# A change to a kernel

A Trainium2 kernel in raw Bass for eight cores. Each change is traced through the code before it is run; then its result is given, and at the end why.

## The inputs

From the reference program:

~~~python
D_MODEL = 2048
BATCH = 4
SEQ = 2048
DEPTH = 1
N_META = 16
S5_WIDTH = 1024
S5_GROUP = 16
S5_GROUPS = S5_WIDTH // S5_GROUP
S5_STATE = 64
N_DIR = 2
CONV_WIDTH = 1024
CONV_K = 3
FFN_HIDDEN = ((math.ceil(8 * D_MODEL / 3) + 255) // 256) * 256
IN_COLS = S5_WIDTH + 3 * CONV_WIDTH + 2 * D_MODEL
RMS_EPS = 1e-6
DT_MIN = 1e-3
DT_MAX = 1e-1
LAM_RE_MAX = -1e-4
kernel_name = 'hybrid_s5_shortconv_gated_encoder_block'
def setup_inputs(seed: int = 0) -> dict:
    key = jax.random.key(seed)
    ks = jax.random.split(key, 32)
    f32 = jnp.float32
    G, P, Q = S5_GROUPS, S5_STATE, S5_GROUP
    def nrm(k, shape, scale):
        return jax.random.normal(k, shape, f32) * scale
    x = nrm(ks[0], (BATCH, SEQ, D_MODEL), 1.0)
    meta = nrm(ks[1], (N_META, D_MODEL), 1.0)
    g_mix_pre = 1.0 + nrm(ks[2], (DEPTH, D_MODEL), 0.02)
    g_mix_post = 1.0 + nrm(ks[3], (DEPTH, D_MODEL), 0.02)
    g_ffn_pre = 1.0 + nrm(ks[4], (DEPTH, D_MODEL), 0.02)
    g_ffn_post = 1.0 + nrm(ks[5], (DEPTH, D_MODEL), 0.02)
    w_in = nrm(ks[6], (DEPTH, D_MODEL, IN_COLS), D_MODEL ** -0.5)
    gate_b = nrm(ks[7], (DEPTH, 2 * D_MODEL), 0.01)
    n_idx = jnp.arange(P, dtype=f32)
    lam_re = -0.5 + nrm(ks[8], (DEPTH, N_DIR, G, P), 0.01)
    lam_im = math.pi * n_idx + nrm(ks[9], (DEPTH, N_DIR, G, P), 0.01)
    log_dt = jax.random.uniform(ks[10], (DEPTH, N_DIR, G), f32,
                                math.log(DT_MIN), math.log(DT_MAX))
    b_re = nrm(ks[11], (DEPTH, N_DIR, G, P, Q), (2.0 * Q) ** -0.5)
    b_im = nrm(ks[12], (DEPTH, N_DIR, G, P, Q), (2.0 * Q) ** -0.5)
    c_re = nrm(ks[13], (DEPTH, N_DIR, G, Q, P), (2.0 * P) ** -0.5)
    c_im = nrm(ks[14], (DEPTH, N_DIR, G, Q, P), (2.0 * P) ** -0.5)
    d_skip = nrm(ks[15], (DEPTH, S5_WIDTH), 1.0)
    w_glu = nrm(ks[16], (DEPTH, S5_WIDTH, S5_WIDTH), S5_WIDTH ** -0.5)
    b_glu = nrm(ks[17], (DEPTH, S5_WIDTH), 0.01)
    w_s_up = nrm(ks[18], (DEPTH, S5_WIDTH, D_MODEL), S5_WIDTH ** -0.5)
    conv_w = nrm(ks[19], (DEPTH, CONV_K, CONV_WIDTH), CONV_K ** -0.5)
    conv_b = nrm(ks[20], (DEPTH, CONV_WIDTH), 0.01)
    w_c_up = nrm(ks[21], (DEPTH, CONV_WIDTH, D_MODEL), CONV_WIDTH ** -0.5)
    w_o = nrm(ks[22], (DEPTH, D_MODEL, D_MODEL), D_MODEL ** -0.5)
    w_ffn_in = nrm(ks[23], (DEPTH, D_MODEL, 2 * FFN_HIDDEN), D_MODEL ** -0.5)
    w_ffn_out = nrm(ks[24], (DEPTH, FFN_HIDDEN, D_MODEL), FFN_HIDDEN ** -0.5)
    return {'x': x, 'meta': meta, 'g_mix_pre': g_mix_pre, 'g_mix_post': g_mix_post,
            'g_ffn_pre': g_ffn_pre, 'g_ffn_post': g_ffn_post, 'w_in': w_in, 'gate_b': gate_b,
            'lam_re': lam_re, 'lam_im': lam_im, 'log_dt': log_dt, 'b_re': b_re, 'b_im': b_im,
            'c_re': c_re, 'c_im': c_im, 'd_skip': d_skip, 'w_glu': w_glu, 'b_glu': b_glu,
            'w_s_up': w_s_up, 'conv_w': conv_w, 'conv_b': conv_b, 'w_c_up': w_c_up,
            'w_o': w_o, 'w_ffn_in': w_ffn_in, 'w_ffn_out': w_ffn_out}
~~~

## The kernel

This version passes the check below. Parts that the changes do not touch are left out, as marked.

~~~python
import math
from contextlib import ExitStack
import numpy as np
import ml_dtypes
import concourse.bass as bass
import concourse.mybir as mybir
from concourse.ap import AP
from concourse.bass_utils import run_bass_kernel_spmd
F32 = mybir.dt.float32
BF16 = mybir.dt.bfloat16
I32 = mybir.dt.int32
ALU = mybir.AluOpType
AF = mybir.ActivationFunctionType
D = 2048
NTOK = 1024
NROW = 2080
NCH = 260
FFN = 5632
NFC = FFN // 128
TWO_PI = 2.0 * math.pi
SIN_S = 1.0 - 1e-5
NCORES = 8
LO = 16512
HI = 229376
NPOS = (130, 258)
EARLY = (1, 3, 5, 7, 9, 11)
TABLE_SET = {AF.Sqrt: "sqrt", AF.Exp: "exp", AF.Gelu_apprx_tanh: "gelu", AF.Sin: "silu", AF.Tanh: "silu", AF.Silu: "silu"}
def mk(v, dims, off=0):
    return AP(v.tensor, v.offset + off, [list(v.ap[0])] + [list(d) for d in dims])
class Op:
    def __init__(self, idx, eng, fns, cost, deps, prio, dma, slot, table, lag):
        self.idx, self.eng, self.fns, self.cost, self.deps = idx, eng, fns, cost, deps
        self.prio, self.dma, self.slot, self.table, self.lag = prio, dma, slot, table, lag
        self.is_output = False
class Sched:
    ENG = ("pe", "act", "dve", "pool", "sp")
    DMA_RATE = 330e3
    BASE = {"A": 0, "S": 100000, "M": 300000}
    BASE_D = {"pe": 200000, "act": 50000, "dve": 50000, "pool": 50000, "sp": 50000}
    def __init__(self, nc, stack):
        self.nc, self.stack = nc, stack
        self.eng = {"pe": nc.tensor, "act": nc.scalar, "dve": nc.vector, "pool": nc.gpsimd, "sp": nc.sync}
        self.ops = []
        self.last_w, self.readers, self.seen = {}, {}, set()
        self.inherit, self.touch, self.tiles = {}, {}, []
        self.stream = "A"
        self.sub = None
    def tile(self, name, shape, dtype, addr):
        nbytes = int(np.prod(shape[1:])) * (2 if dtype == BF16 else 4)
        lo, hi = addr, addr + nbytes
        assert LO + hi <= HI, ("SBUF overflow", name, hi)
        assert name not in self.touch, name
        self.inherit[name] = [n for (n, a, b) in self.tiles if a < hi and lo < b]
        self.touch[name] = set()
        self.tiles.append((name, lo, hi))
        return self.nc.alloc_sbuf_tensor_at(name, list(shape), dtype, offset=LO + addr)
    def add(self, eng, fns, cost, reads, writes, dma=None, slot=None, table=None, lag=0.0, early=0):
        idx = len(self.ops)
        deps = set()
        for k in list(reads) + list(writes):
            tn = k[0] if isinstance(k, tuple) else k
            if k not in self.seen:
# ... lines 63 to 81 left out
        for k in writes:
            self.last_w[k] = idx
            self.readers[k] = []
        base = self.BASE_D[eng] if self.stream == "D" else self.BASE[self.stream]
        prio = ((base + self.sub if self.sub is not None else base) - early, idx)
        self.ops.append(Op(idx, eng, fns, cost, deps, prio, dma, slot, table, lag))
        return self.ops[-1]
    def order(self):
        n = len(self.ops)
        users = [[] for _ in range(n)]
        left = [0] * n
        for o in self.ops:
            left[o.idx] = len(o.deps)
            for d in o.deps:
                users[d].append(o.idx)
# ... lines 97 to 106 left out
        self.start_at = at
        while len(out) < n:
            best = None
            for e in self.ENG:
                if not ready[e]:
                    continue
                t = max(free[e], min(at[i] for i in ready[e]))
                i = min((i for i in ready[e] if at[i] <= t + 1e-9), key=lambda i: self.ops[i].prio)
                if best is None or t < best[0]:
                    best = (t, i, e)
# ... lines 117 to 140 left out
    def emit(self):
        seq = self.order()
        sem = {e: self.stack.enter_context(self.nc.semaphore("s_" + e)) for e in self.ENG}
# ... lines 144 to 147 left out
        def wait(e, src, val):
            if src == e and e == "pe":
                return
            if src not in cnt:
                val = dcnt[src]
            if known[e].get(src, 0) >= val:
                return
            known[e][src] = val
            self.eng[e].wait_ge(sem[src] if src in cnt else dsem[src], val)
        for i in seq:
# ... lines 158 to 165 left out
            if o.dma is not None:
                if o.slot not in dsem:
                    dsem[o.slot] = self.stack.enter_context(self.nc.semaphore("d_" + o.slot))
# ... lines 169 to 178 left out
        for o in self.ops:
            if o.is_output:
                wait("sp", o.slot, 16)
        self.n_sems = len(dsem) + len(cnt)
    def dma(self, q, out, in_, nbytes, slot, reads=(), writes=(), is_output=False, lag=0.0):
        o = self.add(q, [lambda e: e.dma_start(out=out, in_=in_)], 1.0 if q == "pool" else 0.4, reads, writes, dma=nbytes, slot=slot, lag=lag)
        o.is_output = is_output
    def mms(self, items, reads, writes, lag=0.0):
        def one(o, l, r, st, sp):
            return lambda e: e.matmul(o, lhsT=l, rhs=r, start=st, stop=sp)
        fns = [one(*it[:5]) for it in items]
        self.add("pe", fns, sum(max(0.06, it[5] / 2400.0 + 0.0025) for it in items), reads, writes, lag=lag)
    def transposes(self, items, reads, writes, early=100000):
        def one(o, i, idn):
            return lambda e: e.transpose(out=o, in_=i, identity=idn)
        self.add("pe", [one(*it) for it in items], 0.08 * len(items), reads, writes, early=early)
    def act(self, out, in_, func, n, reads, writes, bias=0.0, scale=1.0, accum=None):
        ap = (not isinstance(bias, float)) + (not isinstance(scale, float))
        cost = 0.19 + 0.09 * ap + n / 1200.0 + (0.19 if accum is not None else 0.0)
        kw = {} if accum is None else {"accum_out": accum}
        if func == AF.Copy and isinstance(scale, float) and scale == 1.0:
            fn = lambda e: e.copy(out=out, in_=in_)
        elif isinstance(bias, float) and bias == 0.0:
            fn = lambda e: e.activation(out=out, in_=in_, func=func, scale=scale, **kw)
        else:
            fn = lambda e: e.activation(out=out, in_=in_, func=func, bias=bias, scale=scale, **kw)
        self.add("act", [fn], cost, reads, writes, table=TABLE_SET.get(func))
    def tt(self, out, a, b, op, n, reads, writes, f=1.0):
        self.add("dve", [lambda e: e.tensor_tensor(out=out, in0=a, in1=b, op=op)], (n * f + 151) / 960.0, reads, writes)
    def stt(self, out, in0, scalar, in1, op0, op1, n, reads, writes):
        self.add("dve", [lambda e: e.scalar_tensor_tensor(out=out, in0=in0, scalar=scalar, in1=in1, op0=op0, op1=op1)],
                 (n + 151) / 960.0, reads, writes)
    def ts(self, out, in0, s1, s2, op0, op1, n, reads, writes, f=0.5):
        if s2 is None:
            fn = lambda e: e.tensor_scalar(out=out, in0=in0, scalar1=s1, scalar2=None, op0=op0)
        else:
            fn = lambda e: e.tensor_scalar(out=out, in0=in0, scalar1=s1, scalar2=s2, op0=op0, op1=op1)
        self.add("dve", [fn], (n * f + 151) / 960.0, reads, writes)
    def scan(self, out, d0, d1, n, reads, writes):
        self.add("dve", [lambda e: e.tensor_tensor_scan(out=out, data0=d0, data1=d1, initial=0.0, op0=ALU.mult, op1=ALU.add)],
                 (2 * n + 151) / 960.0, reads, writes)
    def copy(self, out, in_, n, reads, writes, f=1.0):
        self.add("dve", [lambda e: e.tensor_copy(out=out, in_=in_)], (n * f + 151) / 960.0, reads, writes)
    def memset(self, out, val, reads, writes):
        self.add("dve", [lambda e: e.memset(out, val)], 0.07, reads, writes)
    def recip(self, out, in_, reads, writes):
        self.add("dve", [lambda e: e.reciprocal(out=out, in_=in_)], 0.17, reads, writes)
    def rsum(self, out, in_, reads, writes):
        self.add("dve", [lambda e: e.tensor_reduce(out=out, in_=in_, axis=mybir.AxisListType.X, op=ALU.add)], 0.17, reads, writes)
def build_nc():
    nc = bass.Bass("TRN2", target_bir_lowering=False)
    with ExitStack() as stack:
        S = Sched(nc, stack)
        _program(nc, S)
        S.emit()
    print("model", round(S.model_end, 1), "us,", S.n_sems, "semaphores")
    return nc
def _program(nc, S):
    def din(name, shape, dt=F32):
        return nc.dram_tensor(name, list(shape), dt, kind="ExternalInput").ap()
    def scratch(name, shape, dt):
        return nc.dram_tensor(name, list(shape), dt, kind="Internal").ap()
    xseq = din("xseq", [NROW, D])
    lam_d = din("lam", [128, 192])
    pB_d = din("pB", [8, 128, 512])
    vecs_d = din("vecs", [128, 136])
    cf_d = din("cf", [128, 1412])
    cb_d = din("cb", [128, 448], BF16)
    gains_d = din("gains", [4, 128, D])
    w_in = din("w_in", [64, 128, 16 * 128])
    w_glu = din("w_glu", [128, 8 * 1024])
    w_s_up = din("w_s_up", [16, 128, 8 * 128])
    w_c_up = din("w_c_up", [16, 128, 8 * 128])
    w_o = din("w_o", [4, 128, 16 * 512])
    w_fi = din("w_ffn_in", [88, 128, 16 * 128])
    w_fo = din("w_ffn_out", [16, 128, 11 * 512])
    out_d = nc.dram_tensor("out", [NTOK, D], F32, kind="ExternalOutput").ap()
    u_d = scratch("u_d", [2, 8, 128, 8 * 130], BF16)
    g_d = scratch("g_d", [8, 128, 8 * 128], BF16)
    yc_d = scratch("yc_d", [16, 128, NTOK], F32)
    gs_d = scratch("gs_d", [16, 128, NTOK], F32)
    hs_d = scratch("hs_d", [NTOK, D], F32)
    ps = [nc.alloc_psum_tensor("ps%d" % i, [128, 512], F32) for i in range(8)]
    pools = {"s": [0, 1, 2, 3], "d": [4, 5, 6, 7], "all": list(range(8))}
    rr = {"s": 0, "d": 0, "all": 0}
    def bank(p):
        i = pools[p][rr[p] % len(pools[p])]
        rr[p] += 1
        return ps[i], ("ps", i)
    def flat(ap):
        n = len(ap.ap) - 1
        names = "abcdef"[:n]
        return ap.rearrange("p " + " ".join(names) + " -> p (" + " ".join(names) + ")")
    cb = S.tile("cb", [128, 448], BF16, 0)
    kpos = S.tile("kpos", [128, 260], F32, 896)
    vecs = S.tile("vecs", [128, 136], F32, 1952)
    hb = S.tile("hb", [128, 40], F32, 2496)
    small = S.tile("small", [128, 64], F32, 2656)
    identb = cb[:, 0:128]
    I2b = cb[:, 128:192]
    masks = (cb[:, 192:320], cb[:, 320:448])
    V_GB, V_BGLU, V_CW, V_CB, V_DSK = 0, 32, 40, 64, 72
    hT = S.tile("hT", [128, 16, 1026], BF16, 3072)
    XIN = [S.tile("xin%d" % i, [128, D], F32, 35904 + 8192 * i) for i in range(3)]
    gpre = S.tile("gpre", [128, D], F32, 60480)
    XS = [S.tile("xs%d" % i, [128, D], BF16, 68672 + 4096 * i) for i in range(2)]
    wus = S.tile("wus", [128, 8, 16, 128], BF16, 76864)
    hTf = S.tile("hTf", [128, 16, 512], BF16, 109632)
    ubuf = S.tile("ubuf", [128, 8, 8, 130], BF16, 126016)
    uedge = S.tile("uedge", [128, 8, 32], BF16, 142656)
    hTe = S.tile("hTe", [128, 16, 32], BF16, 143168)
    tiles = [("own", t) for t in range(4)] + [("edge", 0)] + [("own", t) for t in range(4, 8)] + [("far", t) for t in range(8)]
    def load_x(i):
        kind, t = tiles[i]
        xb, key = XIN[i % 3], ("xin%d" % (i % 3),)
        slot = "xin%d" % (i % 3)
        if kind == "edge":
            S.dma("sp", xb[0:16, :], xseq[0:16, :], 131072, slot, writes=[key + (0,)])
            S.dma("sp", xb[16:32, :], xseq[NROW - 16:NROW, :], 131072, slot, writes=[key + (1,)])
        else:
            r0 = 16 + 128 * t + (1024 if kind == "far" else 0)
            S.dma("sp", xb[:], xseq[r0:r0 + 128, :], 1048576, slot, writes=[key + (0,), key + (1,)])
    expo = S.tile("expo", [128, 18 * 64], F32, 159808)
    lam = S.tile("lam_s", [128, 192], F32, 207552)
    for i in range(3):
        load_x(i)
        if i == 0:
            S.dma("sp", cb[:], cb_d, 114688, "cb", writes=["cb"])
            S.dma("sp", gpre[:], gains_d[0], 1048576, "gpre", writes=["gpre"])
            S.dma("sp", lam[:], lam_d, 98304, "lam", writes=["lam_s"])
            S.dma("sp", expo[:], cf_d[:, 0:1152], 589824, "expo", writes=["expo"])
            S.dma("sp", vecs[:], vecs_d, 69632, "vecs", writes=["vecs"])
            S.dma("sp", kpos[:], cf_d[:, 1152:1412], 133120, "kpos", writes=["kpos"])
    for m in range(8):
        S.dma("pool", flat(wus[:, m, :, :]), w_in[m], 1048576, "wus%d" % m, writes=[("wus", m)])
    def norm(i):
        kind, t = tiles[i]
        P = 32 if kind == "edge" else 128
        xb, xk = XIN[i % 3], [("xin%d" % (i % 3), 0), ("xin%d" % (i % 3), 1)]
        xs, sk = XS[i % 2], ("xs%d" % (i % 2),)
        sc, ck = small[0:P, i:i + 1], ("small", i)
        S.act(xs[0:P, :], xb[0:P, :], AF.Square, D, xk, [sk, ck], accum=sc)
        S.act(sc, sc, AF.Sqrt, 1, [ck], [ck], bias=1e-6, scale=1.0 / D)
        S.recip(sc, sc, [ck], [ck])
        S.stt(xs[0:P, :], xb[0:P, :], sc, gpre[0:P, :], ALU.mult, ALU.mult, D, xk + [ck, "gpre"], [sk])
    def trans(i):
        kind, t = tiles[i]
        xs, sk = XS[i % 2], ("xs%d" % (i % 2),)
        if kind == "edge":
            pb, pk = bank("d")
            pv = pb[:, 0:256].bitcast(BF16)
            S.transposes([(pv[:, k * 32:(k + 1) * 32], xs[0:32, k * 128:(k + 1) * 128], identb[0:32, 0:32]) for k in range(16)],
                         [sk, "cb"], [pk])
            S.copy(hTe[:], pv.rearrange("p (a b) -> p a b", a=16), 512, [pk], ["hTe"])
            S.copy(hT[:, :, 1024:1025], hTe[:, :, 15:16], 16, ["hTe"], [("hT", 8)])
            return
        for h in range(2):
            pb, pk = bank("d")
            pv = pb[:].bitcast(BF16)
            S.transposes([(pv[:, k * 128:(k + 1) * 128], xs[:, (8 * h + k) * 128:(8 * h + k + 1) * 128], identb) for k in range(8)],
                         [sk, "cb"], [pk])
            src = pv.rearrange("p (a b) -> p a b", a=8)
            if kind == "own":
                dst, dk = hT[:, 8 * h:8 * h + 8, 128 * t:128 * t + 128], ("hT", t)
            else:
                dst, dk = hTf[:, 8 * h:8 * h + 8, 128 * (t % 4):128 * (t % 4) + 128], ("hTf", t % 4)
            if h == 0:
                S.act(dst, src, AF.Copy, 1024, [pk], [dk + (h,)])
            else:
                S.copy(dst, src, 1024, [pk], [dk + (h,)], f=0.5)
        if kind == "far" and t == 0:
            S.copy(hT[:, :, 1025:1026], hTf[:, :, 0:1], 16, [("hTf", 0, 0), ("hTf", 0, 1)], [("hT", 9)])
    def uproj(src, keys, blk, far):
        off = 0 if far else 2
        for m in range(8):
            pb, pk = bank("d")
            S.mms([(pb[:, 0:512], wus[:, m, k, :], src[:, k, :], k == 0, k == 15, 512) for k in range(16)],
                  [("wus", m)] + keys, [pk])
            S.act(ubuf[:, m, 4 * blk:4 * blk + 4, off:off + 128], pb[:].rearrange("p (j n) -> p j n", j=4), AF.Copy, 512,
                  [pk], [("ubuf", m, blk)])
            if blk == 1:
                uout(m, far)
    def uout(m, far):
        S.dma("act", u_d[far, m], flat(ubuf[:, m, :, :]), 266240, "uo%d" % (m % 4), reads=[("ubuf", m, 0), ("ubuf", m, 1), ("ubuf", m, 2)],
              writes=[("u_d", m, far)])
    def uedge_copy(far):
        src = mk(uedge[:], [[32, 8], [1, 8], [8, 2]], off=16 * far)
        dst = mk(ubuf[:], [[1040, 8], [130, 8], [1, 2]], off=128 * far)
        S.copy(dst, src, 128, ["uedge"], [("ubuf", m, 2) for m in range(8)])
    norm(0)
    for i in range(len(tiles)):
        if i + 1 < len(tiles):
            norm(i + 1)
        if i + 3 < len(tiles):
            load_x(i + 3)
        trans(i)
        if i in (3, 8):
            blk = 0 if i == 3 else 1
            uproj(hT[:, :, 512 * blk:512 * blk + 512], [("hT", t, h) for t in range(4 * blk, 4 * blk + 4) for h in range(2)], blk, 0)
        if i == 4:
            pb, pk = bank("d")
            for m in range(8):
                S.mms([(pb[:, 32 * m:32 * m + 32], wus[:, m, k, :], hTe[:, k, :], k == 0, k == 15, 32) for k in range(16)],
                      [("wus", m), "hTe"], [pk])
            S.copy(flat(uedge[:]), pb[:, 0:256], 256, [pk], ["uedge"])
            uedge_copy(0)
        if i == 8:
            uedge_copy(1)
        if i in (12, 16):
            uproj(hTf[:, :, :], [("hTf", t, h) for t in range(4) for h in range(2)], (i - 12) // 4, 1)
    S.stream = "S"
    tbK = S.tile("tbK", [128, 2, 18 * 64], F32, 146496)
    wtab = S.tile("wtab", [128, 2, 8 * 64], F32, 155712)
    sm = S.tile("sm", [128, 16, 64], F32, 208320)
    TT = [S.tile("tt%d" % i, [128, 18 * 64], F32, 172672 + 4608 * i) for i in range(6)]
    qi = S.tile("qi", [128, 18 * 64], I32, 172672 + 4608 * 6)
    halfpi = small[:, 63:64]
    S.memset(halfpi, math.pi / 2, [], [("small", 63)])
    LRE, LIM, LDT = lam[:, 0:64], lam[:, 64:128], lam[:, 128:192]
    (s_lr, s_dt, s_ldt, s_th, s_zr, s_zi, s_den, s_t1, s_t2, s_t3, s_rho, s_phi) = range(12)
    def sv(i):
        return sm[:, i, :]
    def sk(i):
        return ("sm", i)
    NT = 18 * 64
    def range_reduce(r, x, q, n, keys):
        rk, xk, qk = keys
        S.ts(q, x, 1.0 / TWO_PI, None, ALU.mult, None, n, [xk], [qk])
        S.stt(r, q, -TWO_PI, x, ALU.mult, ALU.add, n, [qk, xk], [rk])
    S.ts(sv(s_lr), LRE, -1e-4, None, ALU.min, None, 64, ["lam_s"], [sk(s_lr)])
    S.act(sv(s_dt), LDT, AF.Exp, 64, ["lam_s"], [sk(s_dt)])
    S.tt(sv(s_ldt), sv(s_lr), sv(s_dt), ALU.mult, 64, [sk(s_lr), sk(s_dt)], [sk(s_ldt)])
    S.tt(sv(s_th), LIM, sv(s_dt), ALU.mult, 64, ["lam_s", sk(s_dt)], [sk(s_th)])
    v3 = lambda t: t.rearrange("p (m n) -> p m n", m=18)
    bc18 = lambda v: mk(v, [[0, 18], [1, 64]])
    ARG, EE, SS, CC, T1, T2 = [t[:] for t in TT]
    K_ = ["tt%d" % i for i in range(6)]
# ... lines 416 to 419 left out
    S.act(SS, T1, AF.Sin, NT, [K_[4]], [K_[2]], scale=SIN_S)
    S.act(T2, T1, AF.Abs, NT, [K_[4]], [K_[5]])
    S.act(CC, T2, AF.Sin, NT, [K_[5], ("small", 63)], [K_[3]], bias=halfpi, scale=-SIN_S)
    ARE, AIM = tbK[:, 0, :], tbK[:, 1, :]
# ... lines 424 to 429 left out
    S.tt(sv(s_den), sv(s_t1), sv(s_t2), ALU.add, 64, [sk(s_t1), sk(s_t2)], [sk(s_den)])
    S.recip(sv(s_den), sv(s_den), [sk(s_den)], [sk(s_den)])
    S.ts(sv(s_t3), are1, -1.0, None, ALU.add, None, 64, [kr], [sk(s_t3)])
    S.tt(sv(s_t1), sv(s_t3), sv(s_lr), ALU.mult, 64, [sk(s_t3), sk(s_lr)], [sk(s_t1)])
    S.tt(sv(s_t2), aim1, LIM, ALU.mult, 64, [ki, "lam_s"], [sk(s_t2)])
    S.tt(sv(s_zr), sv(s_t1), sv(s_t2), ALU.add, 64, [sk(s_t1), sk(s_t2)], [sk(s_zr)])
    S.tt(sv(s_zr), sv(s_zr), sv(s_den), ALU.mult, 64, [sk(s_zr), sk(s_den)], [sk(s_zr)])
    S.tt(sv(s_t1), aim1, sv(s_lr), ALU.mult, 64, [ki, sk(s_lr)], [sk(s_t1)])
    S.tt(sv(s_t2), sv(s_t3), LIM, ALU.mult, 64, [sk(s_t3), "lam_s"], [sk(s_t2)])
    S.tt(sv(s_zi), sv(s_t1), sv(s_t2), ALU.subtract, 64, [sk(s_t1), sk(s_t2)], [sk(s_zi)])
    S.tt(sv(s_zi), sv(s_zi), sv(s_den), ALU.mult, 64, [sk(s_zi), sk(s_den)], [sk(s_zi)])
    z8 = lambda i: mk(sv(i), [[0, 8], [1, 64]])
    m8 = lambda v: v.rearrange("p (m n) -> p m n", m=8)
    anr, ani = m8(ARE[:, 512:1024]), m8(AIM[:, 512:1024])
    t1v, t2v = m8(T1[:, 0:512]), m8(T2[:, 0:512])
    WR, WI = wtab[:, 0, :], wtab[:, 1, :]
    S.tt(t1v, anr, z8(s_zr), ALU.mult, 512, [kr, sk(s_zr)], [K_[4]])
    S.tt(t2v, ani, z8(s_zi), ALU.mult, 512, [ki, sk(s_zi)], [K_[5]])
    S.tt(m8(WR), t1v, t2v, ALU.subtract, 512, [K_[4], K_[5]], [("wtab", 0)])
    S.tt(t1v, anr, z8(s_zi), ALU.mult, 512, [kr, sk(s_zi)], [K_[4]])
    S.tt(t2v, ani, z8(s_zr), ALU.mult, 512, [ki, sk(s_zr)], [K_[5]])
    S.tt(m8(WI), t1v, t2v, ALU.add, 512, [K_[4], K_[5]], [("wtab", 1)])
    S.act(sv(s_rho), EE[:, 1024:1088], AF.Copy, 64, [K_[1]], [sk(s_rho)])
    S.ts(sv(s_t1), sv(s_th), 8.0, 2 * TWO_PI, ALU.mult, ALU.add, 64, [sk(s_th)], [sk(s_t1)])
    range_reduce(sv(s_phi), sv(s_t1), qi[:, 0:64], 64, (sk(s_phi), sk(s_t1), "qi"))
    S.ts(hb[:], vecs[:, 0:40], 0.5, None, ALU.mult, None, 40, ["vecs"], ["hb"])
    PT = S.tile("ptmp", [128, 2, 1024], F32, 159808)
    Wt = S.tile("Wt", [128, 2, 8, 128], BF16, 168000)
    M1 = [S.tile("M1_%d" % i, [128, 2, 8, 128], BF16, 172672 + 4096 * i) for i in range(2)]
    Mst = [S.tile("Mst%d" % i, [128, 2, 2, 4, 128], BF16, 180864 + 4096 * i) for i in range(2)]
    Vst = [S.tile("Vst%d" % i, [128, 2, 2, 4, 128], BF16, 189056 + 4096 * i) for i in range(2)]
    tA = S.tile("trA", [128, 1032], F32, 197248)
    tB = S.tile("trB", [128, 1032], I32, 201376)
    pB = S.tile("pB", [128, 4, 128], F32, 205504)
    def prep1(b):
        p = b % 2
        S.dma("sp", flat(pB[:]), pB_d[b], 262144, "pB", writes=["pB"])
        cc = lambda i: mk(pB[:, i, :], [[16, 8], [0, 8], [1, 16]])
        aa = lambda v: mk(v, [[1, 8], [64, 8], [0, 16]], off=8 * b)
        v4 = lambda v: v.rearrange("p (a b c) -> p a b c", a=8, b=8)
        ta, tb = PT[:, 0, :], PT[:, 1, :]
        ka, kb = ("ptmp", 0), ("ptmp", 1)
        w0, w1 = ("wtab", 0), ("wtab", 1)
        m1 = lambda i: flat(M1[p][:, i, :, :])
        ww = lambda i: flat(Wt[:, i, :, :])
        BR, BI, CR, CI = range(4)
        S.tt(v4(ta), cc(BR), aa(WR), ALU.mult, 1024, ["pB", w0], [ka])
        S.tt(v4(tb), cc(BI), aa(WI), ALU.mult, 1024, ["pB", w1], [kb])
        S.tt(ww(0), ta, tb, ALU.subtract, 1024, [ka, kb], [("Wt", 0)])
        S.tt(v4(ta), cc(BI), aa(WR), ALU.mult, 1024, ["pB", w0], [ka])
        S.tt(v4(tb), cc(BR), aa(WI), ALU.mult, 1024, ["pB", w1], [kb])
        S.tt(ww(1), ta, tb, ALU.add, 1024, [ka, kb], [("Wt", 1)])
        S.tt(v4(ta), cc(CR), aa(ARE), ALU.mult, 1024, ["pB", kr], [ka])
# ... lines 483 to 487 left out
    def prep2(b):
        p = b % 2
        WK = [("Wt", 0), ("Wt", 1)]
        MK = [("M1_%d" % p, 0), ("M1_%d" % p, 1)]
        for d in range(2):
            bs = [bank("s") for _ in range(2)]
            items = []
            for gq in range(4):
# ... lines 496 to 502 left out
            for hh in range(2):
                mkey = ("Mst%d" % p, d, hh)
                dst = Mst[p][:, d, hh, :, :]
                S.act(flat(dst), bs[hh][0][:], AF.Copy, 512, [bs[hh][1]], [mkey])
                S.tt(dst, dst, mk(masks[d], [[0, 4], [1, 128]]), ALU.mult, 512, [mkey, "cb"], [mkey], f=0.5)
            bs = [bank("s") for _ in range(2)]
            items = []
            for gq in range(4):
# ... lines 511 to 517 left out
            for hh in range(2):
                S.act(flat(Vst[p][:, d, hh, :, :]), bs[hh][0][:], AF.Copy, 512, [bs[hh][1]], [("Vst%d" % p, d, hh)])
    UB = [S.tile("Ub%d" % i, [128, 8, NCH], BF16, 57408 + 4160 * i) for i in range(2)]
    Xt = S.tile("Xt", [128, 2064], F32, 82112)
    Pt = S.tile("Pt", [128, 2064], F32, 82112 + 8256)
    Qt = S.tile("Qt", [128, 2064], F32, 82112 + 16512)
    CO = [S.tile("CO0", [128, 520], F32, 106880), S.tile("CO1", [128, 1032], F32, 108960)]
    SN = [S.tile("SN0", [128, 1040], F32, 113088), S.tile("SN1", [128, 2064], F32, 117248)]
    RH = [S.tile("RH0", [128, 520], F32, 125504), S.tile("RH1", [128, 1032], F32, 127584)]
    Gt = S.tile("Gt", [128, 2, 2, 4, 128], BF16, 131712)
    yt = S.tile("yt", [128, 8, 128], F32, 135808)
    GO = [S.tile("go%d" % i, [128, 8, 128], BF16, 139904 + 2048 * i) for i in range(2)]
    def load_u(b):
        ub = UB[b % 2]
        for far in range(2):
            for j in range(8):
                src = u_d[far, b].rearrange("(g c) (j n) -> j c g n", g=8, j=8)[j]
                S.dma("sp", ub[16 * j:16 * j + 16, :, 130 * far:130 * far + 130], src, 33280, "ub%d%d" % (far, b % 2), reads=[("u_d", b, far)],
                      writes=[("Ub%d" % (b % 2), j, far)])
    def ukeys(b):
        return [("Ub%d" % (b % 2), j, far) for j in range(8) for far in range(2)]
    def trig(b, d):
        NP = NPOS[d]
        W = 4 * NP
# ... lines 542 to 544 left out
        TK = [("trA", gq) for gq in range(4)]
# ... lines 546 to 555 left out
    def scan_stage(b, d):
        p = b % 2
        NP = NPOS[d]
        W = 4 * NP
        n0 = b * 8 + d * 4
        for gq in range(4):
            bs = [bank("s") for _ in range(2)]
            items = []
            for hh in range(2):
# ... lines 565 to 572 left out
        XK = [("Xt", ri, gq) for ri in range(2) for gq in range(4)]
        PK = [("Pt", 0), ("Pt", 1)]
        SK = [("SN%d" % d, 0), ("SN%d" % d, 1)]
        two = lambda t: t[:, 0:2 * W].rearrange("p (r w) -> p r w", r=2)
        swap = lambda t, w: mk(t[:], [[-w, 2], [1, w]], off=w)
        S.tt(two(Pt), two(Xt), mk(CO[d][:], [[0, 2], [1, W]]), ALU.mult, 2 * W, XK + ["CO%d" % d], PK)
        S.tt(Qt[:, 0:2 * W], Xt[:, 0:2 * W], SN[d][:], ALU.mult, 2 * W, XK + SK, ["Qt"])
# ... lines 580 to 585 left out
        ss = mk(SN[d][:], [[-W, 2], [NP, 4], [1, 128]], off=W + k0)
        o3 = lambda t: t[:, 0:1024].rearrange("p (r a k) -> p r a k", r=2, a=4)
        S.tt(o3(Xt), zs, cs, ALU.mult, 1024, PK + ["CO%d" % d], XK)
        S.tt(o3(Qt), zs, ss, ALU.mult, 1024, PK + SK, ["Qt"])
        S.tt(Gt[:, d, :, :, :].rearrange("p r a k -> p r (a k)"), Xt[:, 0:1024].rearrange("p (r k) -> p r k", r=2), swap(Qt, 512), ALU.add, 1024,
             XK + ["Qt"], [("Gt", d)])
    def out_stage(b):
        p = b % 2
        for g8 in range(8):
            S.act(yt[:, g8, :], UB[p][:, g8, 2:130], AF.Copy, 128, ukeys(b) + ["vecs"], [("yt", g8 // 4)],
                  scale=vecs[:, V_DSK + 8 * b + g8:V_DSK + 8 * b + g8 + 1])
        bs = [bank("s") for _ in range(2)]
        items = []
        for gq in range(4):
# ... lines 600 to 613 left out
        for hh in range(2):
            v = flat(yt[:, 4 * hh:4 * hh + 4, :])
            S.tt(v, v, bs[hh][0][:], ALU.add, 512, [("yt", hh), bs[hh][1]], [("yt", hh)])
        go, gk = GO[b % 2], "go%d" % (b % 2)
        S.act(flat(go[:]), flat(yt[:]), AF.Gelu_apprx_tanh, 1024, [("yt", 0), ("yt", 1)], [gk])
        S.dma("sp", g_d[b], flat(go[:]), 262144, gk, reads=[gk], writes=[("g_d", b)])
    S.sub = 0
    prep1(0)
    prep2(0)
    S.sub = 9
# ... lines 624 to 627 left out
        S.sub = 10 * (b + 1)
# ... lines 629 to 639 left out
    S.sub = None
    S.stream = "D"
    WR_ = [S.tile("wr%d" % i, [128, 16, 128], BF16, 35904 + 4096 * i) for i in range(3)]
    xcs = S.tile("xcs", [128, 1280], F32, 48192)
    vv = S.tile("vv", [128, NTOK], F32, 53312)
    cv = S.tile("cv", [128, 8, NTOK], BF16, 65728)
    ring = [0]
    def wload(src, k=16):
        i = ring[0] % 3
        ring[0] += 1
        S.dma("pool", flat(WR_[i][:, 0:k, :]), src, k * 65536, "wr%d" % i, writes=[("wr%d" % i,)])
        return WR_[i], ("wr%d" % i,)
    HT = [("hT", t, h) for t in range(8) for h in range(2)]
    HALO = [("hT", 8), ("hT", 9)]
    S3 = [(0, 342), (342, 684), (684, 1026)]
    def xmap(lo, hi):
        if hi <= 1024:
            return [(lo, hi, lo + 128)]
        return [(lo, 1024, lo + 128), (1024, 1025, 0), (1025, 1026, 1279)]
    for j in range(8):
        for s in (0, 2):
            wb, wk = wload(w_in[8 + 8 * s + j])
            for (lo, hi) in S3:
                pb, pk = bank("d")
                S.mms([(pb[:, 0:hi - lo], wb[:, k, :], hT[:, k, lo:hi], k == 0, k == 15, hi - lo) for k in range(16)],
                      [wk] + HT + HALO, [pk])
# ... lines 666 to 672 left out
        ZK = [("xcs", lo, a) for (lo, hi) in S3 for (a, z, c) in xmap(lo, hi)]
# ... lines 674 to 682 left out
        for blk in range(2):
            cs = slice(512 * blk, 512 * blk + 512)
            pb, pk = bank("d")
            S.mms([(pb[:, 0:512], wb[:, k, :], hT[:, k, cs], k == 0, k == 15, 512) for k in range(16)], [wk] + HT, [pk])
            S.tt(cv[:, j, cs], pb[:], vv[:, cs], ALU.mult, 512, [pk, "vv"], [("cv", j, blk)])
    CV = [[("cv", j, blk) for j in range(8)] for blk in range(2)]
    TC = [S.tile("tc%d" % i, [128, 512], F32, 48192 + 2048 * i) for i in range(2)]
    YS = [S.tile("ys%d" % i, [128, 512], F32, 52352 + 2048 * i) for i in range(2)]
    for m in range(16):
        wc, wck = wload(w_c_up[m], 8)
        wg, wgk = wload(w_in[48 + m])
        for blk in range(2):
            cs = slice(512 * blk, 512 * blk + 512)
            pc, pck = bank("d")
            S.mms([(pc[:], wc[:, k, :], cv[:, k, cs], k == 0, k == 7, 512) for k in range(8)], [wck] + CV[blk], [pck])
            pg, pgk = bank("d")
            S.mms([(pg[:], wg[:, k, :], hT[:, k, cs], k == 0, k == 15, 512) for k in range(16)], [wgk] + HT, [pgk])
            S.act(TC[blk][:], pg[:], AF.Tanh, 512, [pgk, "hb"], ["tc%d" % blk], bias=hb[:, 16 + m:17 + m], scale=0.5)
            S.stt(YS[blk][:], TC[blk][:], 1.0, pc[:], ALU.add, ALU.mult, 512, ["tc%d" % blk, pck], ["ys%d" % blk])
            S.dma("sp", yc_d[m][:, cs], YS[blk][:], 262144, "ys%d" % blk, reads=["ys%d" % blk], writes=[("yc_d", m, blk)], lag=4.0)
    for m in EARLY:
        wg, wgk = wload(w_in[32 + m])
        for blk in range(2):
            cs = slice(512 * blk, 512 * blk + 512)
            pg, pgk = bank("d")
            S.mms([(pg[:], wg[:, k, :], hT[:, k, cs], k == 0, k == 15, 512) for k in range(16)], [wgk] + HT, [pgk])
            S.act(YS[blk][:], pg[:], AF.Tanh, 512, [pgk, "hb"], ["ys%d" % blk], bias=hb[:, m:m + 1], scale=0.5)
            S.dma("sp", gs_d[m][:, cs], YS[blk][:], 262144, "ys%d" % blk, reads=["ys%d" % blk], writes=[("gs_d", m, blk)], lag=4.0)
    S.stream = "M"
    wgl = S.tile("wgl", [128, 8, 1024], BF16, 144000)
    for kq in range(2):
        S.dma("pool", flat(wgl[:, 4 * kq:4 * kq + 4, :]), w_glu[:, 4096 * kq:4096 * kq + 4096], 2097152, "wgl%d" % kq, writes=[("wgl", kq)])
    gT = S.tile("gT", [128, 8, 8, 128], BF16, 160384)
    for b in range(8):
# ... lines 717 to 719 left out
    GK = [("gT", b, g8) for b in range(8) for g8 in range(8)]
    g3 = S.tile("g3", [128, 8, NTOK], BF16, 179264)
    YR = [S.tile("yr%d" % i, [128, NTOK], F32, 195648 + 4096 * i) for i in range(4)]
    WM = [S.tile("wm%d" % i, [128, 24, 128], BF16, 35904 + 6144 * i) for i in range(3)]
    TS = [S.tile("tsm%d" % i, [128, 512], F32, 54336 + 2048 * i) for i in range(4)]
    mgd = S.tile("mgd", [128, 16, NTOK], BF16, 64576)
    GS = [S.tile("gs%d" % i, [128, NTOK], F32, 162880 + 4096 * i) for i in range(2)]
    gT2 = gT[:].rearrange("p b i n -> p b (i n)")
    for m in range(8):
        for blk in range(2):
            pb, pk = bank("all")
            S.mms([(pb[:], wgl[:, k, 128 * m:128 * m + 128], gT2[:, k, 512 * blk:512 * blk + 512], k == 0, k == 7, 512) for k in range(8)],
                  [("wgl", 0), ("wgl", 1)] + GK, [pk])
# ... lines 733 to 737 left out
    for m in range(16):
        wi = m % 3
        wb, wk = WM[wi], "wm%d" % wi
        S.dma("pool", flat(wb[:, 0:8, :]), w_s_up[m], 524288, wk + "s", writes=[(wk, 0)])
        yr, yk = YR[m % 4], ("yr%d" % (m % 4),)
        if m in EARLY:
# ... lines 744 to 746 left out
        else:
            S.dma("pool", flat(wb[:, 8:24, :]), w_in[32 + m], 1048576, wk + "g", writes=[(wk, 1)])
        S.dma("sp", yr[:], yc_d[m], 524288, "yr%d" % (m % 4), reads=[("yc_d", m, 0), ("yc_d", m, 1)], writes=[yk])
        for blk in range(2):
# ... lines 751 to 755 left out
            else:
                pg, pgk = bank("all")
                S.mms([(pg[:], wb[:, 8 + k, :], hT[:, k, cs], k == 0, k == 15, 512) for k in range(16)], [(wk, 1)] + HT, [pgk])
                S.act(t[:], pg[:], AF.Tanh, 512, [pgk, "hb"], [tk], bias=hb[:, m:m + 1], scale=0.5)
                src, sk_ = t[:], tk
            pc, pck = bank("all")
            S.mms([(pc[:], wb[:, k, :], g3[:, k, cs], k == 0, k == 7, 512) for k in range(8)], [(wk, 0)] + G3, [pck])
            S.stt(t[:], src, 1.0, pc[:], ALU.add, ALU.mult, 512, [sk_, pck], [tk])
            S.stt(mgd[:, m, cs], t[:], 0.5, yr[:, cs], ALU.mult, ALU.add, 512, [tk, yk], [("mgd", m, blk)])
    wo = S.tile("wo", [128, 4, 16, 512], BF16, 97344)
    for nb in range(4):
        for kq in range(4):
            S.dma("pool", flat(wo[:, nb, 4 * kq:4 * kq + 4, :]), w_o[nb][:, 2048 * kq:2048 * kq + 2048], 1048576, "wo%d" % nb,
                  reads=[("mgd", max(0, 4 * nb + kq - 2), 0)], writes=[("wo", nb, kq)])
    gpost = S.tile("gpost", [128, D], F32, 162880)
    gfpre = S.tile("gfpre", [128, D], F32, 171072)
    S.dma("sp", gpost[:], gains_d[1], 1048576, "gpost", writes=["gpost"])
    S.dma("sp", gfpre[:], gains_d[2], 1048576, "gfpre", writes=["gfpre"])
    OS = [S.tile("os%d" % i, [128, D], F32, 179264 + 8192 * i) for i in range(2)]
    xr = S.tile("xr", [128, D], F32, 195648)
    XG = [S.tile("xg%d" % i, [128, D], BF16, 203840 + 4096 * i) for i in range(2)]
    hN = S.tile("hN", [128, 16, NTOK], BF16, 3072)
    ssq = S.tile("ssq", [128, 48], F32, 212032)
    sg = S.tile("sg", [128, 32], F32, 212224)
    def rnorm(dst, dk, src, srck, bias):
        S.act(dst, src, AF.Sqrt, 1, srck, [dk], bias=bias, scale=1.0 / D)
        S.recip(dst, dst, [dk], [dk])
    for t in range(8):
# ... lines 784 to 786 left out
        for nb in range(4):
            pb, pk = bank("all")
            S.mms([(pb[:], mgd[:, k, 128 * t:128 * t + 128], wo[:, nb, k, :], k == 0, k == 15, 512) for k in range(16)],
                  [("wo", nb, kq) for kq in range(4)] + [("mgd", m, t // 4) for m in range(16)], [pk])
            S.act(xg[:, 0:512], pb[:], AF.Square, 512, [pk], [xk, ("ssq", t, nb)], accum=ssq[:, 4 * t + nb:4 * t + nb + 1])
            S.tt(os_[:, 512 * nb:512 * nb + 512], pb[:], gpost[:, 512 * nb:512 * nb + 512], ALU.mult, 512, [pk, "gpost"], [(ok, nb)])
        OK = [(ok, nb) for nb in range(4)]
# ... lines 794 to 802 left out
        for h in range(2):
            pb, pk = bank("all")
            pv = pb[:].bitcast(BF16)
            S.transposes([(pv[:, k * 128:(k + 1) * 128], xg[:, (8 * h + k) * 128:(8 * h + k + 1) * 128], identb) for k in range(8)],
# ... lines 807 to 813 left out
    WF = [S.tile("wf%d" % i, [128, 16, 128], BF16, 35904 + 4096 * i) for i in range(5)]
    SG = [S.tile("sgt%d" % i, [128, 512], F32, 56384 + 2048 * i) for i in range(4)]
    agr = S.tile("agr", [128, NFC, NTOK], BF16, 64576)
    fr = [0]
    def fload(src):
        i = fr[0] % 5
        fr[0] += 1
        S.dma("pool", flat(WF[i][:]), src, 1048576, "wf%d" % i, writes=[("wf%d" % i,)])
        return WF[i], ("wf%d" % i,)
    HN = [[("hN", t, h) for t in range(4 * blk, 4 * blk + 4) for h in range(2)] for blk in range(2)]
    for mi in range(NFC):
        wg, wgk = fload(w_fi[mi])
        wu, wuk = fload(w_fi[NFC + mi])
        for blk in range(2):
            cs = slice(512 * blk, 512 * blk + 512)
            pg, pgk = bank("all")
            S.mms([(pg[:], wg[:, k, :], hN[:, k, cs], k == 0, k == 15, 512) for k in range(16)], [wgk] + HN[blk], [pgk])
            pu, puk = bank("all")
            S.mms([(pu[:], wu[:, k, :], hN[:, k, cs], k == 0, k == 15, 512) for k in range(16)], [wuk] + HN[blk], [puk])
            ti = (2 * mi + blk) % 4
            S.act(SG[ti][:], pg[:], AF.Silu, 512, [pgk], ["sgt%d" % ti])
            S.tt(agr[:, mi, cs], pu[:], SG[ti][:], ALU.mult, 512, [puk, "sgt%d" % ti], [("agr", mi, blk)])
    WFO = [S.tile("wfo%d" % i, [128, 11, 512], BF16, 154688 + 11264 * i) for i in range(4)]
    gp2a = S.tile("gp2a", [128, 1536], F32, 199744)
    gp2b = S.tile("gp2b", [128, 512], F32, 205888)
    S.dma("sp", gp2a[:], gains_d[3][:, 0:1536], 786432, "gp2a", writes=["gp2a"])
    S.dma("sp", gp2b[:], gains_d[3][:, 1536:2048], 262144, "gp2b", writes=["gp2b"])
    facc = S.tile("facc", [128, 8, 1536], F32, 3072)
    HSA = [S.tile("hsa0", [128, 1536], F32, 52224), None]
    HSB = [S.tile("hsb0", [128, 512], F32, 58368), S.tile("hsb1", [128, 512], F32, 209280)]
    STG = [S.tile("stg%d" % i, [128, 512], F32, 60416 + 2048 * i) for i in range(2)]
    fs = S.tile("fs", [128, 48], F32, 208000)
    sqj = S.tile("sqj", [128, 512], BF16, 208256)
    def evac(t, nb, pb, pk):
        S.act(sqj[:], pb[:], AF.Square, 512, [pk], ["sqj", ("fs", t, nb)], accum=fs[:, 4 * t + nb:4 * t + nb + 1])
        if nb < 3:
            S.tt(facc[:, t, 512 * nb:512 * nb + 512], pb[:], gp2a[:, 512 * nb:512 * nb + 512], ALU.mult, 512, [pk, "gp2a"], [("facc", t, nb)])
        else:
            S.tt(STG[t % 2][:], pb[:], gp2b[:], ALU.mult, 512, [pk, "gp2b"], ["stg%d" % (t % 2)])
    def fomm(t, kc, pb, pk):
        S.mms([(pb[:], agr[:, 11 * kc + k, 128 * t:128 * t + 128], WFO[kc][:, k, :], kc == 0 and k == 0, kc == 3 and k == 10, 512)
               for k in range(11)], [("wfo%d" % kc,)] + [("agr", 11 * kc + k, t // 4) for k in range(11)], [pk])
    for nb in range(4):
        for kc in range(4):
            S.dma("pool", flat(WFO[kc][:]), w_fo[4 * kc + nb], 11 * 262144, "wfo%d" % kc,
                  reads=[("agr", 14 + 6 * kc, 0)] if nb == 0 else [], writes=[("wfo%d" % kc,)])
            if nb == 3:
# ... lines 861 to 867 left out
    HSA[1] = S.tile("hsa1", [128, 1536], F32, 199744)
    def load_h(t):
        i = t % 2
        S.dma("sp", HSA[i][:], hs_d[128 * t:128 * t + 128, 0:1536], 786432, "hsa%d" % i, reads=[("hs_d", t)], writes=["hsa%d" % i])
        S.dma("sp", HSB[i][:], hs_d[128 * t:128 * t + 128, 1536:2048], 262144, "hsb%d" % i, reads=[("hs_d", t)], writes=["hsb%d" % i])
    load_h(0)
    load_h(1)
    for t in range(8):
        i = t % 2
        pb, pk = ps[t], ("ps", t)
# ... lines 878 to 884 left out
        for c in range(3 if t == 7 else 1):
            lo, hi = (512 * c, 512 * c + 512) if t == 7 else (0, 1536)
            FK = [("facc", t, nb) for nb in range(lo // 512, hi // 512)]
# ... lines 888 to 909 left out
def _blocks(w, n):
    k, c = w.shape[0] // 128, w.shape[1] // n
    return np.ascontiguousarray(np.asarray(w).reshape(k, 128, c, n).transpose(2, 1, 0, 3)).reshape(c, 128, k * n)
def _core_inputs(inp, b, half, shared):
    x = np.asarray(inp["x"])[b]
    meta = np.asarray(inp["meta"])
    z16 = np.zeros((16, D), np.float32)
    perm = lambda r: r.reshape(128, 8, D).transpose(1, 0, 2).reshape(1024, D)
    if half == 0:
        xseq = np.concatenate([meta, perm(x[:1024]), perm(x[1024:]), z16], 0)
# ... lines 920 to 938 left out
    def fm(v):
        return np.asarray(v, np.float32).reshape(-1, 128).T
# ... lines 941 to 949 left out
    vecs[:, 72:136] = np.tile(np.asarray(inp["d_skip"][0]).reshape(64, 16).T, (8, 1))
# ... lines 951 to 953 left out
_NC_CACHE = {}
def kernel(**inputs):
# ... lines 956 to 968 left out
    nc = _NC_CACHE["nc"]
    res = run_bass_kernel_spmd(nc, in_maps, core_ids=list(range(NCORES)))
    out = np.zeros((4, 2048, D), np.float32)
    for c in range(NCORES):
# ... lines 973 to 979 left out
~~~

## The check

Each version is built for the chip and then run in the instruction-level simulator with its race detector on. The run must end, and the outputs must be finite and agree with the reference within bounds. A version can fail by a data race, a semaphore race, a deadlock, NaN or inf, wrong values, a read of memory that it has not written, or a refusal by the build. The simulator fills memory that was never written with NaN and refuses most reads of bytes that still belong to an earlier tile.

## Change 1, to the kernel above

~~~diff
--- before.py
+++ after.py
@@ -259,8 +259,8 @@
     gs_d = scratch("gs_d", [16, 128, NTOK], F32)
     hs_d = scratch("hs_d", [NTOK, D], F32)
     ps = [nc.alloc_psum_tensor("ps%d" % i, [128, 512], F32) for i in range(8)]
-    pools = {"s": [0, 1, 2, 3], "d": [4, 5, 6, 7], "all": list(range(8))}
-    rr = {"s": 0, "d": 0, "all": 0}
+    pools = {"s": [0, 1, 2, 3], "a": [4, 5], "t": [6, 7], "d": [4, 5, 6, 7], "all": list(range(8))}
+    rr = {"s": 0, "a": 0, "t": 0, "d": 0, "all": 0}
     def bank(p):
         i = pools[p][rr[p] % len(pools[p])]
         rr[p] += 1
@@ -282,6 +282,7 @@
     XIN = [S.tile("xin%d" % i, [128, D], F32, 35904 + 8192 * i) for i in range(3)]
     gpre = S.tile("gpre", [128, D], F32, 60480)
     XS = [S.tile("xs%d" % i, [128, D], BF16, 68672 + 4096 * i) for i in range(2)]
+    slot_of = lambda i: i % 2 if i < 9 else (2, 3, 0, 1)[(i - 9) % 4]
     wus = S.tile("wus", [128, 8, 16, 128], BF16, 76864)
     hTf = S.tile("hTf", [128, 16, 512], BF16, 109632)
     ubuf = S.tile("ubuf", [128, 8, 8, 130], BF16, 126016)
@@ -315,7 +316,7 @@
         kind, t = tiles[i]
         P = 32 if kind == "edge" else 128
         xb, xk = XIN[i % 3], [("xin%d" % (i % 3), 0), ("xin%d" % (i % 3), 1)]
-        xs, sk = XS[i % 2], ("xs%d" % (i % 2),)
+        xs, sk = XS[slot_of(i)], ("xs%d" % slot_of(i),)
         sc, ck = small[0:P, i:i + 1], ("small", i)
         S.act(xs[0:P, :], xb[0:P, :], AF.Square, D, xk, [sk, ck], accum=sc)
         S.act(sc, sc, AF.Sqrt, 1, [ck], [ck], bias=1e-6, scale=1.0 / D)
@@ -323,9 +324,9 @@
         S.stt(xs[0:P, :], xb[0:P, :], sc, gpre[0:P, :], ALU.mult, ALU.mult, D, xk + [ck, "gpre"], [sk])
     def trans(i):
         kind, t = tiles[i]
-        xs, sk = XS[i % 2], ("xs%d" % (i % 2),)
+        xs, sk = XS[slot_of(i)], ("xs%d" % slot_of(i),)
         if kind == "edge":
-            pb, pk = bank("d")
+            pb, pk = bank("t")
             pv = pb[:, 0:256].bitcast(BF16)
             S.transposes([(pv[:, k * 32:(k + 1) * 32], xs[0:32, k * 128:(k + 1) * 128], identb[0:32, 0:32]) for k in range(16)],
                          [sk, "cb"], [pk])
@@ -333,7 +334,7 @@
             S.copy(hT[:, :, 1024:1025], hTe[:, :, 15:16], 16, ["hTe"], [("hT", 8)])
             return
         for h in range(2):
-            pb, pk = bank("d")
+            pb, pk = bank("t")
             pv = pb[:].bitcast(BF16)
             S.transposes([(pv[:, k * 128:(k + 1) * 128], xs[:, (8 * h + k) * 128:(8 * h + k + 1) * 128], identb) for k in range(8)],
                          [sk, "cb"], [pk])
@@ -351,7 +352,7 @@
     def uproj(src, keys, blk, far):
         off = 0 if far else 2
         for m in range(8):
-            pb, pk = bank("d")
+            pb, pk = bank("a")
             S.mms([(pb[:, 0:512], wus[:, m, k, :], src[:, k, :], k == 0, k == 15, 512) for k in range(16)],
                   [("wus", m)] + keys, [pk])
             S.act(ubuf[:, m, 4 * blk:4 * blk + 4, off:off + 128], pb[:].rearrange("p (j n) -> p j n", j=4), AF.Copy, 512,
@@ -359,14 +360,13 @@
             if blk == 1:
                 uout(m, far)
     def uout(m, far):
-        S.dma("act", u_d[far, m], flat(ubuf[:, m, :, :]), 266240, "uo%d" % (m % 4), reads=[("ubuf", m, 0), ("ubuf", m, 1), ("ubuf", m, 2)],
+        S.dma("act", u_d[far, m], flat(ubuf[:, m, :, :]), 266240, "uo%d%d" % (far, m), reads=[("ubuf", m, 0), ("ubuf", m, 1), ("ubuf", m, 2)],
               writes=[("u_d", m, far)])
     def uedge_copy(far):
         src = mk(uedge[:], [[32, 8], [1, 8], [8, 2]], off=16 * far)
         dst = mk(ubuf[:], [[1040, 8], [130, 8], [1, 2]], off=128 * far)
         S.copy(dst, src, 128, ["uedge"], [("ubuf", m, 2) for m in range(8)])
-    norm(0)
-    for i in range(len(tiles)):
+    def stage_a(i):
         if i + 1 < len(tiles):
             norm(i + 1)
         if i + 3 < len(tiles):
@@ -376,7 +376,7 @@
             blk = 0 if i == 3 else 1
             uproj(hT[:, :, 512 * blk:512 * blk + 512], [("hT", t, h) for t in range(4 * blk, 4 * blk + 4) for h in range(2)], blk, 0)
         if i == 4:
-            pb, pk = bank("d")
+            pb, pk = bank("a")
             for m in range(8):
                 S.mms([(pb[:, 32 * m:32 * m + 32], wus[:, m, k, :], hTe[:, k, :], k == 0, k == 15, 32) for k in range(16)],
                       [("wus", m), "hTe"], [pk])
@@ -386,6 +386,9 @@
             uedge_copy(1)
         if i in (12, 16):
             uproj(hTf[:, :, :], [("hTf", t, h) for t in range(4) for h in range(2)], (i - 12) // 4, 1)
+    norm(0)
+    for i in range(5):
+        stage_a(i)
     S.stream = "S"
     tbK = S.tile("tbK", [128, 2, 18 * 64], F32, 146496)
     wtab = S.tile("wtab", [128, 2, 8 * 64], F32, 155712)
@@ -453,6 +456,11 @@
     S.ts(sv(s_t1), sv(s_th), 8.0, 2 * TWO_PI, ALU.mult, ALU.add, 64, [sk(s_th)], [sk(s_t1)])
     range_reduce(sv(s_phi), sv(s_t1), qi[:, 0:64], 64, (sk(s_phi), sk(s_t1), "qi"))
     S.ts(hb[:], vecs[:, 0:40], 0.5, None, ALU.mult, None, 40, ["vecs"], ["hb"])
+    S.stream = "A"
+    XS += [S.tile("xs%d" % (2 + i), [128, D], BF16, 197248 + 4096 * i) for i in range(2)]
+    for i in range(5, len(tiles)):
+        stage_a(i)
+    S.stream = "S"
     PT = S.tile("ptmp", [128, 2, 1024], F32, 159808)
     Wt = S.tile("Wt", [128, 2, 8, 128], BF16, 168000)
     M1 = [S.tile("M1_%d" % i, [128, 2, 8, 128], BF16, 172672 + 4096 * i) for i in range(2)]
~~~

### Trace

**Step 1. The hunks.**
- Pools: adds "a" = banks 4, 5 and "t" = banks 6, 7, with counters; "d" stays 4..7.
- `slot_of`: tiles 0..8 use `i % 2`; tiles 9..16 use 2, 3, 0, 1, 2, 3, 0, 1.
- `norm` and `trans`: buffer and key go through `slot_of`.
- `trans`: both transpose sites move to "t".
- `uproj`: moves to "a".
- `uout`: semaphore slot `uo%d%d`, 16 names in place of 4.
- The stage loop becomes `stage_a(i)`; the edge projection moves to "a".
- `norm(0)` and stages 0..4 are traced before stream "S".
- After the S setup: tiles `xs2` at 197248 and `xs3` at 201344, stages 5..16, then "S" again.

**Step 2. Do the new tiles exist when first indexed?** `XS[2]` is first needed by `norm(9)`, called in `stage_a(8)`, after `XS +=`. `stage_a(4)` calls only `norm(5)`, slot 1. The `+=` extends the list that the closures hold. The names are new, so `assert name not in self.touch` holds. 205440 + 16512 = 221952 ≤ 229376.

**Step 3. Slot rotation.** Trace order is `norm(i+1)`, then `trans(i)`. Tiles 7..13 take slots 1, 0, 2, 3, 0, 1, 2.
- `norm(9)` writes xs2 while `trans(8)` reads xs0.
- `norm(11)` writes xs0, last read by `trans(8)`, traced earlier under the same key `("xs0",)`.
- `norm(13)` writes xs2 after `trans(9)`.
- The last tile, 16, uses slot 1; tile 15 uses slot 0.

No neighbours share a slot. Buffer and key come from one function, and each first read of xs2 and xs3 follows `norm`'s write of all 128 partitions.

**Step 4. What lies under xs2 and xs3?** xs2 covers 197248..201344 and xs3 covers 201344..205440. The tiles `tt0..5` start at 172672 + 4608·i: tt4 ends at 195712 and tt5 covers 195712..200320. `qi` covers 200320..204928. `lam` starts at 207552. So `inherit["xs2"]` = tt5, qi and `inherit["xs3"]` = qi.

The last uses of tt5 (`t2v` in the `WI` lines) and of `qi` (`range_reduce(... qi[:, 0:64] ...)`) are traced above the `XS +=` line, so both touch sets are complete when `norm(9)` first names the key. The lines of `add` that turn `inherit` into dependencies are left out. Printed: `tile` records every overlapping earlier tile, and `add` branches on `if k not in self.seen` with `tn = k[0]` = "xs2". After the insertion point the printed code uses `tA` and `tB`, not `T2` or `qi`; most of `trig` is left out.

**Step 5. What comes over xs2 and xs3 later?** `trA` covers 197248..201376, `trB` 201376..205504, and `pB` starts at 205504, clear of xs3. trA inherits tt5, qi, xs2 and xs3 (32 bytes); trB inherits qi and xs3. Both are declared after stage 16 is traced, so the last readers, `trans(13)` and `trans(14)`, are on record. The later `yr0..3`, `xr`, `xg0`, `gp2a`, `wfo3` and `hsa1` find the new tiles in `self.tiles` by the same range test.

**Step 6. Was anything harmed by moving stages 5..16 behind the S setup?** The S setup declares `tbK` (146496 up), `wtab`, `sm`, `TT`, `qi`. The highest tile written by stage A below them is `hTe`, ending at 143168 + 1024 = 144192, so there is no overlap. `small` uses columns 0..16 under `("small", i)` against column 63. Tiles that reuse stage A bytes (`UB`, `Xt`, `CO`, `SN`, `RH`, `Gt`, `yt`, `GO`, `WR_`) are declared after stage 16. `S.sub` is still `None` at both stage A loops.

Do the closures pick up rebound names? `sk` becomes a function in `_program`, but `norm` and `trans` assign `sk` locally. `pb`, `pk`, `blk` are now locals of `stage_a`, assigned before use. `tiles`, `vecs`, `gpre`, `wus`, `small` are not rebound in printed lines. The lambdas capture arguments, so later rebinding is harmless.

**Step 7. Can the new edges form a cycle?** New chain: S setup → `norm(9)` → `trans(9..16)` → first write of trA/trB. The S setup reads only `lam_s`, `expo` and `vecs`, all loaded in the prologue, its own tiles and column 63 of `small`, which its own memset writes. Every edge points to a lower index. `order` takes only ready ops into one sequence, and `emit` walks it, so each wait names work already emitted. In `wait`, `val = dcnt[src]` covers the DMAs emitted so far on that slot, which were themselves issued after earlier waits. The graph stays acyclic.

**Step 8. PSUM banks.** Pool "t": tile 0 takes 6, 7, and so do tiles 1..3; the edge tile takes 6 alone; from tile 5 on h=0 takes 7 and h=1 takes 6, through tile 16. Pool "a": `uproj` at i=3 takes 4, 5, ... eight times; the edge projection takes 4; later `uproj` calls start at 5. The key is `("ps", i)` whichever pool returns the bank, so reuse and stream "D" are tied by bank. With `rr["d"]` untouched, D starts at bank 4.

Could two engines read one bank? In stage A each bank fill has one evacuator: ACT for h=0 and `uproj`, DVE for h=1, the edge and `uedge`. The next PE write names the same key in `writes`. The Trainium skill, "PSUM — Partial Sum Buffer", asks for guarding by bank, which this key does.

Accumulation: each `uproj` group opens with `k == 0`. The eight edge groups share bank 4 but run one after another, and a first matmul clears bits, not data, so finished columns survive until the copy. Each stage A `bank()` result is consumed before the next two calls, so two banks suffice.

**Step 9. The `uout` semaphores.** Each of `uo00..uo17` carries one DMA and rises once to 16; a waiter gets `dcnt` = 16, the full count. The Trainium skill, "DMA: Bandwidth & Descriptors", warns about two DMAs in flight on one semaphore; this hunk removes such sharing. No name collides with `ub%d%d`. The count grows by 12. The printed slots come to about 85, plus 5 engine semaphores and a few in left-out lines, against 256 in hardware; how many a kernel may allocate, the Trainium skill does not say.

The `ubuf` reuse: `uedge_copy(1)` and the far `uproj` write keys that `uout(m, 0)` reads, in the same trace order as before, and now wait on a private semaphore.

**Step 10. The new schedule meets the remaining shared slots.** `xin1` carries two edge DMAs, and `ub..` and `wo..` carry several. `wait` replaces the value by `dcnt[src]`, everything issued on the slot so far. A later DMA issued on a slot with no order against an earlier wait could still be reported. For `xin`, the next load writes the keys that `norm` read, which orders it after that wait. For `ub`, `ukeys` makes readers depend on all 16 loads. The rest of `emit` is left out. This remains a small residual risk, since timing shifts.

**Step 11. Weighing.** No fault is certain on the printed lines. Ranked possibilities: first, a semaphore race on a shared DMA slot exposed by the new order; second, a late use of `tt5` or `qi` in left-out lines; third, a semaphore allocation limit. The riskiest new access is `norm(9)` writing xs2 over tt5 and qi, closed by `self.inherit[name] = [...]` together with the position of `XS +=` below the last `range_reduce`. The arithmetic is unchanged. The forecast is that the version passes.

Verdict before the run: it passes the check (chance of passing: 84 in 100).

### Result

The version passed the check. It also gave the right result on a Trainium2 chip.

## Why change 1 passed

A near version failed with a semaphore race:

~~~text
SemaphoreRace: Activation (I-1440) increments semaphore 129:d_uo1 from 16 to 32 and is not ordered after SP (I-1359)'s wait for it >= 16, which can be met by Activation (I-1329) (incremented it to 16) and also by this update: on hardware the wait may pass after either.
~~~

From that version to this one:

~~~diff
--- before.py
+++ after.py
@@ -361,5 +361,5 @@
                 uout(m, far)
     def uout(m, far):
-        S.dma("act", u_d[far, m], flat(ubuf[:, m, :, :]), 266240, "uo%d" % (m % 4), reads=[("ubuf", m, 0), ("ubuf", m, 1), ("ubuf", m, 2)],
+        S.dma("act", u_d[far, m], flat(ubuf[:, m, :, :]), 266240, "uo%d%d" % (far, m), reads=[("ubuf", m, 0), ("ubuf", m, 1), ("ubuf", m, 2)],
               writes=[("u_d", m, far)])
     def uedge_copy(far):
~~~

The weak place was the completion semaphore of `uout`. With `"uo%d" % (m % 4)`, `uo1` carries four stores: m = 1 and 5, far = 0 and 1. `wait` sets `val = dcnt[src]`, the count issued so far. The message does not name the pair. Likely I-1329 is `uout(1, 0)`, I-1359 is SP's wait in `load_u(1)` for `("u_d", 1, 0)`, and I-1440 is `uout(5, 0)`, which shares no key with that load.

The rule behind the message: a DMA increment that a `>=` wait for another DMA on the same semaphore did not count must be ordered after that wait or after the updates that it counted. The Trainium skill, "DMA: Bandwidth & Descriptors", agrees. Early engine increments of a second DMA can fill the count before the first has landed. `"uo%d%d" % (far, m)` gives 16 slots of one DMA each, so 16 means that store landed.

The original kernel shares these slots and passes. Its likely protection (not run): `Ub1` (61568..65728) overlaps `gpre` (60480..68672), so its load follows `norm(16)`. There `norm(16)` reused `xs0` after the transposes of `trans(14)`, which in pool "d" take the banks of m = 6 and 7 of the first far `uproj`. Those banks are evacuated into `ubuf` only after `uout(6, 0)` and `uout(7, 0)` have read it, so both far = 0 stores on `uo1` were likely counted in the wait. With `slot_of`, `norm(16)` needs only `trans(12)`, and pool "t" frees the transposes from the `uproj` banks. The load can then fall between the two stores.

The trace in hindsight. Step 9 decided it: one DMA per `uo` slot. It read the hunk as removing a sharing and did not see that `slot_of` and pool "t" likely make it necessary.

Three steps hold false facts. Step 5 lists "`yr0..3`" as overlapping the new tiles; `yr3` starts at 207936, above 205440, so only `yr0..2` do. Step 7 puts `trans(9..16)` before the first write of `trA` and `trB`; only tiles 9, 10, 13 and 14 use `xs2` and `xs3`, so the new edges do not hold that write for `trans(15)` or `trans(16)`. Step 9 says the printed slots "come to about 85"; they number 78.

Steps 4, 5, 7 and 10 rested on left-out lines of `add`, `order`, `emit` and `trig`. The result settles all three doubts for this schedule: no race reported on the remaining shared slots, no late `tt5` or `qi` conflict, no semaphore limit reached.

To carry over. When a change adds buffer slots or splits PSUM pools so that consumers can run earlier, list the DMAs on each shared completion semaphore. Check that every later DMA on it is either counted in a consumer's wait or ordered after that wait or after the completion of the DMAs that it counted.
